# A change to a kernel

A Trainium2 kernel in Tile for eight cores. Each change is traced through the code before it is run; then its result is given, and at the end why.

## The reference

~~~python
import math
import jax, jax.numpy as jnp
from jax import lax
import numpy as np
D_MODEL = 2048
BATCH = 1
SEQ = 256
DEPTH = 1
HEAD_DIM = 64
N_Q_HEADS = 16
N_KV_HEADS = 4
Q_PER_KV = N_Q_HEADS // N_KV_HEADS
ATTN_WIDTH = N_Q_HEADS * HEAD_DIM
KV_WIDTH = N_KV_HEADS * HEAD_DIM
WINDOW = 128
BLOCK = 128
NUM_BUCKETS = 32
MAX_EXACT = NUM_BUCKETS // 2
MAX_DISTANCE = 128
CONV_CHANNELS = D_MODEL // 2
CONV_WIDTH = 31
D_FF = ((8 * D_MODEL + 3 * 256 - 1) // (3 * 256)) * 256
EPS = 1e-6
IN_SIZES = [ATTN_WIDTH, KV_WIDTH, KV_WIDTH, CONV_CHANNELS, CONV_CHANNELS, D_MODEL, D_MODEL]
IN_WIDTH = sum(IN_SIZES)
IN_SPLITS = [int(s) for s in np.cumsum(IN_SIZES)[:-1]]
N_MOD = 6
kernel_name = "hybrid_swa_sink_conformer_conv_gated_block"
def rms_norm(x, g):
    xf = x.astype(jnp.float32)
    y = xf * lax.rsqrt(jnp.mean(xf * xf, axis=-1, keepdims=True) + EPS)
    return (y * g.astype(jnp.float32)).astype(x.dtype)
def layer_norm(x, g, b):
    xf = x.astype(jnp.float32)
    mu = jnp.mean(xf, axis=-1, keepdims=True)
    var = jnp.mean(jnp.square(xf - mu), axis=-1, keepdims=True)
    y = (xf - mu) * lax.rsqrt(var + EPS)
    return (y * g.astype(jnp.float32) + b.astype(jnp.float32)).astype(x.dtype)
def t5_causal_bucket(dist):
    n = jnp.maximum(dist, 0)
    nf = jnp.maximum(n, 1).astype(jnp.float32)
    large = MAX_EXACT + (jnp.log(nf / MAX_EXACT) / math.log(MAX_DISTANCE / MAX_EXACT)
                         * (NUM_BUCKETS - MAX_EXACT)).astype(jnp.int32)
    large = jnp.minimum(large, NUM_BUCKETS - 1)
    return jnp.where(n < MAX_EXACT, n, large)
def sliding_window_attention(q, k, v, rel_bias, sinks, q_g, k_g):
    b_sz, s_len = q.shape[0], q.shape[1]
    nb = s_len // BLOCK
    q = rms_norm(q, q_g)
    k = rms_norm(k, k_g)
    qb = q.reshape(b_sz, nb, BLOCK, N_KV_HEADS, Q_PER_KV, HEAD_DIM)
    def band(t):
        tb = t.reshape(b_sz, nb, BLOCK, N_KV_HEADS, HEAD_DIM)
        prev = jnp.concatenate([jnp.zeros_like(tb[:, :1]), tb[:, :-1]], axis=1)
        return jnp.concatenate([prev, tb], axis=2)
    kw, vw = band(k), band(v)
    logits = jnp.einsum('bnqhgd,bnkhd->bnhgqk', qb, kw).astype(jnp.float32) * (HEAD_DIM ** -0.5)
    q_off = jnp.arange(BLOCK)
    k_off = jnp.arange(2 * BLOCK)
    dist = q_off[:, None] + BLOCK - k_off[None, :]
    bias = rel_bias.astype(jnp.float32)[t5_causal_bucket(dist)]
    bias = jnp.transpose(bias, (2, 0, 1)).reshape(N_KV_HEADS, Q_PER_KV, BLOCK, 2 * BLOCK)
    allowed = (dist >= 0) & (dist < WINDOW)
    real_key = (jnp.arange(nb)[:, None, None] > 0) | (k_off[None, None, :] >= BLOCK)
    mask = allowed[None] & real_key
    logits = jnp.where(mask[None, :, None, None], logits + bias, -jnp.inf)
    sink = sinks.astype(jnp.float32).reshape(N_KV_HEADS, Q_PER_KV)[None, None, :, :, None, None]
    m = jnp.maximum(jnp.max(logits, axis=-1, keepdims=True), sink)
    p = jnp.exp(logits - m)
    probs = p / (jnp.sum(p, axis=-1, keepdims=True) + jnp.exp(sink - m))
    out = jnp.einsum('bnhgqk,bnkhd->bnqhgd', probs.astype(v.dtype), vw)
    return out.reshape(b_sz, s_len, ATTN_WIDTH)
def conformer_conv(a, gate, conv_w, conv_b, ln_g, ln_b, w_out):
    u = a * jax.nn.sigmoid(gate)
    u = lax.conv_general_dilated(
        u, conv_w[:, None, :].astype(u.dtype), window_strides=(1,),
        padding=[(CONV_WIDTH - 1, 0)], dimension_numbers=('NWC', 'WIO', 'NWC'),
        feature_group_count=CONV_CHANNELS) + conv_b
    u = jax.nn.silu(layer_norm(u, ln_g, ln_b))
    return u @ w_out
def setup_float32(seed: int = 0) -> dict:
    key = jax.random.key(0)
    ks = jax.random.split(key, 24)
    nrm = lambda k, shape, s: jax.random.normal(k, shape, jnp.float32) * s
    d = D_MODEL
    return {
        "x": nrm(ks[0], (BATCH, SEQ, d), 1.0),
        "c": nrm(ks[1], (BATCH, d), 1.0),
        "w_ada": nrm(ks[2], (DEPTH, d, N_MOD * d), 0.5 * d ** -0.5),
        "b_ada": nrm(ks[3], (DEPTH, N_MOD * d), 0.02),
        "norm_mix_g": 1.0 + nrm(ks[4], (DEPTH, d), 0.02),
        "w_in": nrm(ks[5], (DEPTH, d, IN_WIDTH), d ** -0.5),
        "q_norm_g": 1.0 + nrm(ks[6], (DEPTH, HEAD_DIM), 0.02),
        "k_norm_g": 1.0 + nrm(ks[7], (DEPTH, HEAD_DIM), 0.02),
        "attn_sinks": nrm(ks[8], (DEPTH, N_Q_HEADS), 0.5),
        "rel_bias": nrm(ks[9], (NUM_BUCKETS, N_Q_HEADS), 0.5),
        "w_attn_out": nrm(ks[10], (DEPTH, ATTN_WIDTH, d), ATTN_WIDTH ** -0.5),
        "conv_w": nrm(ks[11], (DEPTH, CONV_WIDTH, CONV_CHANNELS), CONV_WIDTH ** -0.5),
        "conv_b": nrm(ks[12], (DEPTH, CONV_CHANNELS), 0.02),
        "conv_ln_g": 1.0 + nrm(ks[13], (DEPTH, CONV_CHANNELS), 0.02),
        "conv_ln_b": nrm(ks[14], (DEPTH, CONV_CHANNELS), 0.02),
        "w_conv_out": nrm(ks[15], (DEPTH, CONV_CHANNELS, d), CONV_CHANNELS ** -0.5),
        "w_mix_out": nrm(ks[16], (DEPTH, d, d), d ** -0.5),
        "norm_ffn_g": 1.0 + nrm(ks[17], (DEPTH, d), 0.02),
        "w_ffn_in": nrm(ks[18], (DEPTH, d, 2 * D_FF), d ** -0.5),
        "w_ffn_out": nrm(ks[19], (DEPTH, D_FF, d), D_FF ** -0.5),
    }
def reference_float32(x, c, w_ada, b_ada, norm_mix_g, w_in, q_norm_g, k_norm_g, attn_sinks, rel_bias,
              w_attn_out, conv_w, conv_b, conv_ln_g, conv_ln_b, w_conv_out, w_mix_out,
              norm_ffn_g, w_ffn_in, w_ffn_out):
    b_sz, s_len = x.shape[0], x.shape[1]
    c_act = jax.nn.silu(c)
    for l in range(DEPTH):
        mod = (c_act @ w_ada[l] + b_ada[l])[:, None, :]
        sh_m, sc_m, gt_m, sh_f, sc_f, gt_f = jnp.split(mod, N_MOD, axis=-1)
        h = rms_norm(x, norm_mix_g[l]) * (1.0 + sc_m) + sh_m
        q, k, v, ca, cb, g_attn, g_conv = jnp.split(h @ w_in[l], IN_SPLITS, axis=-1)
        q = q.reshape(b_sz, s_len, N_Q_HEADS, HEAD_DIM)
        k = k.reshape(b_sz, s_len, N_KV_HEADS, HEAD_DIM)
        v = v.reshape(b_sz, s_len, N_KV_HEADS, HEAD_DIM)
        y_attn = sliding_window_attention(q, k, v, rel_bias, attn_sinks[l],
                                          q_norm_g[l], k_norm_g[l]) @ w_attn_out[l]
        y_conv = conformer_conv(ca, cb, conv_w[l], conv_b[l], conv_ln_g[l], conv_ln_b[l],
                                w_conv_out[l])
        merged = jax.nn.sigmoid(g_attn) * y_attn + jax.nn.sigmoid(g_conv) * y_conv
        x = x + gt_m * (merged @ w_mix_out[l])
        h = rms_norm(x, norm_ffn_g[l]) * (1.0 + sc_f) + sh_f
        f_gate, f_up = jnp.split(h @ w_ffn_in[l], 2, axis=-1)
        x = x + gt_f * ((jax.nn.silu(f_gate) * f_up) @ w_ffn_out[l])
    return x
_drawn_inputs = setup_float32
def setup_float32(seed=0):
    import zlib
    import numpy as np
    out = dict(_drawn_inputs(seed))
    spreads = {}
    factors = {'b_ada': 2.994,
     'norm_mix_g': 8.0,
     'q_norm_g': 8.0,
     'k_norm_g': 8.0,
     'attn_sinks': 139.947,
     'rel_bias': 3.959,
     'conv_b': 8.0,
     'conv_ln_g': 29.52,
     'conv_ln_b': 30.882,
     'norm_ffn_g': 8.0}
    for name, (base, spread) in spreads.items():
        noise = np.random.default_rng([zlib.crc32(name.encode()), seed]).standard_normal(out[name].shape)
        drawn = base * np.exp(spread * noise) if base else spread * noise
        out[name] = __import__('jax').numpy.asarray(drawn.astype(out[name].dtype))
    for name, factor in factors.items():
        out[name] = (out[name] * factor).astype(out[name].dtype)
    return out
def setup_inputs():
    return {k: jnp.asarray(v).astype(jnp.bfloat16) for k, v in setup_float32(0).items()}
def reference(**inputs):
    out = reference_float32(**{k: v.astype(jnp.float32) for k, v in inputs.items()})
    return jax.tree.map(lambda v: v.astype(jnp.bfloat16), out)
~~~

## The kernel

This version passes the check below. Parts that the changes do not touch are left out, as marked.

~~~python
import math
import numpy as np
import ml_dtypes
import concourse.bass as bass
import concourse.tile as tile
from concourse import mybir
from concourse.kernels.custom_comms.operand import get_peer_info
from concourse.libnrt import PhysicalAddress
from concourse.replica_groups import get_cc_xor_peer_info, logical_to_physical_core_id
F32 = mybir.dt.float32
BF = mybir.dt.bfloat16
ACT = mybir.ActivationFunctionType
ALU = mybir.AluOpType
AX = mybir.AxisListType
ET = mybir.EngineType
D = 2048
NCORE = 8
FF = 5632
# ... lines 19 to 41 stand in the diff
    large = 16 + (np.log(nf / np.float32(16)) / np.float32(math.log(128 / 16)) * np.float32(16)).astype(np.int32)
    large = np.minimum(large, 31)
    return np.where(n < 16, n, large)
def _constants():
    ident = np.eye(128, dtype=np.float32)
    anti = ident[::-1]
    hot = np.zeros((128, 384), np.float32)
    bk = _buckets()
# ... lines 50 to 56 left out
def kernel(tc, ins, outs):
    nc = tc.nc
    out = outs[0]
    pe, dve, act, pool, sp = nc.tensor, nc.vector, nc.scalar, nc.gpsimd, nc.sync
# ... lines 61 to 64 left out
    with (
        tc.sbuf_pool(name="wp", bufs=1) as wp,
        tc.sbuf_pool(name="ap", bufs=1) as ap,
        tc.sbuf_pool(name="tp", bufs=2) as tp,
        tc.psum_pool(name="pp", bufs=6) as pp,
        tc.psum_pool(name="ps", bufs=2) as ps,
        tc.manual_schedule(engines={ET.PE, ET.Activation, ET.DVE, ET.SP, ET.Pool}),
    ):
        inflight = []
        depth = [4]
        def sp_after(ins_, prev, why):
            tc.add_manual_dep(
                ins_.ins, prev.ins.name,
                mybir.DependencyInfo(mybir.DependencyClass.Sync, mybir.DependencyReason.DATA),
                reason=why,
            )
        def stream(dst, src, after=None):
            ins_ = sp.dma_start(out=dst, in_=src)
            if after is not None:
                sp_after(ins_, after, "exchange first")
            if len(inflight) >= depth[0]:
                sp_after(ins_, inflight[-depth[0]], "stream depth")
            inflight.append(ins_)
# ... lines 88 to 95 stand in the diff
        P2 = ap.tile([34, 128], BF, name="P2")
        P3 = ap.tile([2, 128], BF, name="P3")
        act.dma_start(out=P1[0:16, :], in_=ins["c"].rearrange("o (k p) -> (o k) p", p=128))
        cb = ap.tile([128, 256], BF, name="cb")
        hotb = ap.tile([33, 384], BF, name="hotb")
# ... lines 101 to 111 stand in the diff
        onesf = ap.tile([128, 128], F32, name="onesf")
        dve.memset(onesf[:], 1.0)
        mhalf = ap.tile([128, 8], F32, name="mhalf")
        dve.memset(mhalf[:], -0.5)
        rinvb = ap.tile([128, 257], F32, name="rinvb")
        dve.memset(rinvb[:], 1.0)
        upad = ap.tile([128, 286], BF, name="upad")
        dve.memset(upad[:], 0.0)
        warm = ap.tile([128, 1], F32, name="warm")
        act.activation(warm[:], onesf[:, 0:1], ACT.Square)
        tg = ap.tile([128, 2, 512], F32, name="tg")
        st = ap.tile([128, 2, 2], F32, name="st")
        pool.dma_start(out=P2[0:31, :], in_=ins["conv_w"][0])
        pool.dma_start(out=P2[31:32, :], in_=ins["conv_b"][:, :])
        pool.dma_start(out=P2[32:33, :], in_=ins["conv_ln_g"][:, :])
        pool.dma_start(out=P2[33:34, :], in_=ins["conv_ln_b"][:, :])
# ... lines 128 to 130 left out
        for i, nm in enumerate(("q_norm_g", "k_norm_g")):
            for h in range(2):
                pool.dma_start(out=P3[i:i + 1, 64 * h:64 * h + 64], in_=ins[nm][:, :])
        def late_params():
            pool.dma_start(out=hotb[:], in_=cbf_d[0:33, 256:640])
            pool.dma_start(out=cb[:, 128:256], in_=cbf_d[:, 128:256])
            pool.dma_start(out=rb[0:32, :], in_=ins["rel_bias"][:, :], allow_slow_non_contiguous=True)
            pool.dma_start(out=snk[:], in_=ins["attn_sinks"][0:1, :].to_broadcast([128, 2]))
        cf = ap.tile([128, 128], F32, name="cf")
        xs = ap.tile([128, 2, 256], BF, name="xs")
        wada = {s: wp.tile([128, 16, 256], BF, name=f"wada{s}", offset=ada_off[s]) for s in (1, 0)}
        ada_src = ins["w_ada"][0]
# ... lines 143 to 149 stand in the diff
        wg = [wp.tile([128, 16, 256], BF, name=f"wg{i}", offset=45056 + 8192 * i) for i in range(2)]
        wco = wp.tile([128, 8, 256], BF, name="wco", offset=86016)
        wao = wp.tile([128, 8, 256], BF, name="wao", offset=90112)
        wmix = wp.tile([128, 16, 256], BF, name="wmix", offset=94208)
        win = ins["w_in"][0]
# ... lines 155 to 161 stand in the diff
        def half_rows(h, r0, rows, col, ncol):
            base = par * 1024 if h == 0 else 1024 - par * 1024
            return win[bass.ds(base + r0, rows), :][:, bass.ds(col, ncol)].rearrange("(k p) c -> p k c", p=128)
        for k4 in range(2):
            for j, c0 in enumerate((1536, 2560)):
                stream(wcab[:, 4 * k4:4 * k4 + 4, j, :], half_rows(0, 512 * k4, 512, pair * 256 + c0, 256))
        for k4 in range(2):
            stream(wqkv[:, 4 * k4:4 * k4 + 4, 0:256], half_rows(0, 512 * k4, 512, pair * 256, 256))
        for j, c0 in enumerate((1024, 1280)):
            stream(wqkv[:, :, 256 + 64 * j:320 + 64 * j], half_rows(0, 0, 1024, pair * 64 + c0, 64))
        for i, c0 in enumerate((3584, 5632)):
            for k4 in range(4):
                stream(wg[i][:, 4 * k4:4 * k4 + 4, :], half_rows(k4 // 2, 512 * (k4 % 2), 512, pid * 256 + c0, 256))
        def stream_mid():
            for s in (2, 4, 3):
                wada[s] = wp.tile([128, 16, 256], BF, name=f"wada{s}", offset=ada_off[s])
            for w, nm in ((wco, "w_conv_out"), (wao, "w_attn_out")):
                for k4 in range(2):
                    stream(w[:, 4 * k4:4 * k4 + 4, :], kview(ins[nm][0], 512 * k4, 512))
            load_ada(2)
            for k4 in range(4):
                stream(wmix[:, 4 * k4:4 * k4 + 4, :], kview(ins["w_mix_out"][0], 512 * k4, 512))
            load_ada(4)
            load_ada(3)
        def ffn_chunks(wfi_t, c0, cn):
            wfi = ins["w_ffn_in"][0]
# ... lines 188 to 194 stand in the diff
                after = None
        def stream_ffn_out():
            wfo = wp.tile([128, 6, 8, 256], BF, name="wfo", offset=45056)
            wfo_src = ins["w_ffn_out"][0].rearrange("(r f) c -> f r c", r=8)
            def rows(j):
                for r4 in range(2):
                    stream(wfo[:, j, 4 * r4:4 * r4 + 4, :], wfo_src[128 * j:128 * j + 128, 4 * r4:4 * r4 + 4, :])
            for j in (0, 1, 2):
                rows(j)
            stream(wfo[0:64, 5, :, :], wfo_src[640:704, :, :])
            wada[5] = wp.tile([128, 16, 256], BF, name="wada5", offset=ada_off[5])
            load_ada(5)
            rows(3)
# ... lines 208 to 214 stand in the diff
        h16 = [ap.tile([128, 8, 256], BF, name=f"h16{i}") for i in range(2)]
        sall = ap.tile([128, 8, 4], F32, name="sall")
        usend = ap.tile([128, 256], BF, name="usend")
        uall = ap.tile([128, 8, 256], BF, name="uall")
        asend = ap.tile([128, 256], BF, name="asend")
        aall = ap.tile([128, 8, 256], BF, name="aall")
        msend = [ap.tile([128, 2, 128], BF, name=f"msend{h}") for h in range(2)]
        mallb = ap.tile([128, 2, 8, 256], BF, name="mallb")
        mall = [mallb[:, t] for t in range(2)]
        x1send = [ap.tile([128, 2, 129 - t], BF, name=f"x1send{t}") for t in range(2)]
        x1all = [ap.tile([128, 8, 258 - 2 * t], BF, name=f"x1all{t}") for t in range(2)]
# ... lines 226 to 229 left out
        gsend = [ap.tile([128, 384 if j == 3 else 256], BF, name=f"gsend{j}") for j in range(5)]
        g35 = mallb[:].rearrange("p t r f -> p (t r f)")[:, 0:3072].rearrange("p (r f) -> p r f", r=8)
        gall = [h16[0][:], h16[1][:], uall[:], g35, aall[:]]
        osend = [ap.tile([128, 256], BF, name=f"osend{t}") for t in range(2)]
        oall = [x1all[t][:].rearrange("p r f -> p (r f)")[:, 0:2048].rearrange("p (r f) -> p r f", r=8) for t in range(2)]
        identb = cb[:, 0:128]
        antib = cb[:, 128:256]
        identf = cf[:, :]
# ... lines 238 to 244 stand in the diff
            def gather(o, i, pat):
                s = cc.sems[nsem[0]]
                nsem[0] += 1
                inc = cc.remote_dma_broadcast_einops(o, i, remote_sem=s, repeat=pat)
                cc.wait_inc(s, inc, acquire=[o])
            def swap(o, i):
                s = cc.sems[nsem[0]]
                nsem[0] += 1
                for arm in tc.SwitchCoreId([ET.Pool], n=128):
                    p = get_cc_xor_peer_info(arm.logical, 1)
                    cc.remote_dma(o, i, remote_sem=s, pid=p.peer_pid, routing_id=p.peer_routing_id, dma_engine_mask=p.peer_dma_mask)
                cc.wait_inc(s, 16, acquire=[o])
            def address(arm, r):
                lg = arm.logical - arm.logical % 8 + r
                return PhysicalAddress.from_phys(logical_to_physical_core_id(lg, 0), node_id=arm.pa.node_id)
            def collect(o, i):
                s = cc.sems[nsem[0]]
                nsem[0] += 1
                for arm in tc.SwitchCoreId([ET.Pool], n=128):
# ... lines 264 to 270 stand in the diff
            ms = ap.tile([128, 2], F32, name="ms")
            rin = ap.tile([128, 2], F32, name="rin")
            PT = ap.tile([128, 68], F32, name="PT")
            th = ap.tile([128, 16], F32, name="th")
            cact = ap.tile([128, 16], BF, name="cact")
            convw = ap.tile([128, 31], F32, name="convw")
            lnh = ap.tile([128, 2], F32, name="lnh")
            def taps(eng, j0, j1):
                for j in range(j0, j1):
                    if eng is act:
                        act.activation(diag[:, j, :], identb, ACT.Copy, scale=convw[:, j:j + 1])
# ... lines 282 to 338 stand in the diff
                    for k in range(16):
                        pe.matmul(pm[:, hf:hf + 1], wada[s][:, k, 128 * hf:128 * hf + 128], cact[:, k:k + 1],
                                  start=(k == 0), stop=(k == 15))
                return pm
            mods = ap.tile([128, 6, 2], F32, name="mods")
            def add_bias(s, pm):
                dve.tensor_tensor(mods[:, s, :], pm[:], PT[:, 16 + 2 * s:18 + 2 * s], op=ALU.add)
            def scale_of(dst, s, g0):
                dve.scalar_tensor_tensor(dst, mods[:, s, :], 1.0, PT[:, g0:g0 + 2], op0=ALU.add, op1=ALU.mult)
            late_params()
# ... lines 349 to 360 stand in the diff
            heat(5)
            pb = ps.tile([2, 384], F32, name="pb", tag="sm")
            pe.matmul(pb[:], rb[:], hotb[:], start=True, stop=True)
            brow = ap.tile([2, 384], BF, name="brow")
            dve.tensor_copy(brow[:], pb[:])
            pool.dma_start(out=fscr[:, :], in_=brow[:])
            taps(pool, 19, 31)
            bias = ap.tile([128, 2, 256], BF, name="bias")
            for h in range(2):
                v = fscr[h:h + 1, 0:1]
                toe = bass.AP(tensor=v.tensor, offset=v.offset, ap=[[1, 128], [1, 256]])
                pool.dma_start(out=bias[:, h, :], in_=toe)
            taps(dve, 16, 19)
            taps(act, 10, 12)
            dve.tensor_copy(cf[:], identb)
            pwarm = pp.tile([128, 512], F32, name="pwarm", tag="acc")
            for i in range(6):
# ... lines 378 to 391 stand in the diff
                for k in range(8):
                    for j in range(2):
                        pe.matmul(pc[j][:, blk, :], wcab[:, k, j, 128 * blk:128 * blk + 128], hT(k), start=(k == 0), stop=(k == 7))
            csend = tg[:, 0, :]
            act.copy(csend[:, 256:512], pc[1][:, bass.ds(1 - apar, 1), :].rearrange("p o f -> p (o f)"))
            dve.tensor_copy(csend[:, 0:256], pc[0][:, bass.ds(1 - vpar, 1), :].rearrange("p o f -> p (o f)"))
            swap(crecv[:], csend)
            pq = [pp.tile([128, 384], F32, name=f"pq{t}", tag="acc") for t in range(2)]
            qsend = tg[:, 1, :].rearrange("p (t f) -> p t f", t=2)
            qs = ap.tile([128, 2, 256], F32, name="qs")
            for t in range(2):
                for k in range(8):
                    pe.matmul(pq[t][:], hT(k)[:, 128 * t:128 * t + 128], wqkv[:, k, :], start=(k == 0), stop=(k == 7))
                act.copy(qsend[:, t, 0:128], pq[t][:, bass.ds(128 - apar * 128, 128)])
                act.copy(qsend[:, t, 128:256], pq[t][:, 256:384])
            swap(qrecv[:].rearrange("p t f -> p (t f)"), tg[:, 1, :])
            def qkv_sum(t):
                dve.tensor_tensor(qs[:, t, 0:128], pq[t][:, bass.ds(vpar * 128, 128)], qrecv[:, t, 0:128], op=ALU.add)
                dve.tensor_tensor(qs[:, t, 128:256], pq[t][:, 256:384], qrecv[:, t, 128:256], op=ALU.add)
            ptq = ps.tile([128, 2], BF, name="ptq", tag="sm")
            pe.transpose(ptq[:], P3[:], identb[0:2, 0:2])
            dve.tensor_copy(PT[:, 66:68], ptq[:])
            qg = ap.tile([128, 1], F32, name="qg")
            dve.tensor_scalar(qg[:], PT[:, 66:67], 0.125, None, op0=ALU.mult)
            kg = PT[:, 67:68]
# ... lines 417 to 419 left out
            dve.tensor_scalar(nsnf[:], snk[:], -1.0, None, op0=ALU.mult)
            xTp = ps.tile([128, 2, 256], BF, name="xTp", tag="sm")
            for kk in range(2):
                for t in range(2):
                    pe.transpose(xTp[:, kk, 128 * t:128 * t + 128], xs[:, t, 128 * kk:128 * kk + 128], identb)
            xT = ap.tile([128, 2, 256], F32, name="xT")
            act.copy(xT[:], xTp[:])
            pg = [pp.tile([128, 512], F32, name=f"pg{i}", tag="acc") for i in range(2)]
            def gate(i, q0, q1):
                for kk, k in [(q // 16, q % 16) for q in range(q0, q1)]:
                    pe.matmul(pg[i][:, 256 * kk:256 * kk + 256], wg[i][:, k, 128 * kk:128 * kk + 128], hT(k),
                              start=(k == 0), stop=(k == 15))
            def gate_tanh(i):
                act.activation(tg[:, i, :], pg[i][:], ACT.Tanh, scale=0.5)
            gate(0, 0, 12)
            cs = [ap.tile([128, 256], F32, name=f"cs{j}") for j in range(2)]
            for j in (1, 0):
                dve.tensor_tensor(cs[j][:], pc[j][:, bass.ds(vpar, 1), :].rearrange("p o f -> p (o f)"),
                                  crecv[:, 256 * j:256 * j + 256], op=ALU.add)
            tb = tp.tile([128, 256], F32, name="tb")
            act.activation(tb[:], cs[1][:], ACT.Tanh, scale=0.5)
            dve.scalar_tensor_tensor(upad[:, 30:286], tb[:], 1.0, cs[0][:], op0=ALU.add, op1=ALU.mult)
            pv = pp.tile([128, 256], F32, name="pv", tag="acc")
            acc = ap.tile([128, 256], F32, name="cacc")
            dve.tensor_scalar(acc[:], upad[:, 0:256], convw[:, 0:1], PT[:, 63:64], op0=ALU.mult, op1=ALU.add)
            for j in range(1, 4):
                dve.scalar_tensor_tensor(acc[:], upad[:, j:j + 256], convw[:, j:j + 1], acc[:], op0=ALU.mult, op1=ALU.add)
            for j in range(4, 31):
                pe.matmul(pv[:], diag[:, j, :], upad[:, j:j + 256], start=(j == 4), stop=(j == 30))
            wfi_t = wp.tile([128, 16, 2, 704], BF, name="wfi", offset=0)
# ... lines 450 to 455 left out
            def qk_stats(t):
                sq = tp.tile([128, 192], F32, name="sq")
                act.activation(sq[:], qs[:, t, 0:192], ACT.Square)
                dve.tensor_reduce(ssq[:, t, :], sq[:].rearrange("p (g d) -> p g d", d=64), axis=AX.X, op=ALU.add)
                dve.tensor_scalar(ssq[:, t, :], ssq[:, t, :], 1.0 / 64, EPS, op0=ALU.mult, op1=ALU.add)
                rsqrt_pool(rq[:, t, :], ssq[:, t, :], 3, "rq")
                act.copy(vb[:, t, :], qs[:, t, 192:256])
            def qk_scale(t):
                q_ = tp.tile([128, 256], F32, name="qk")
                dve.tensor_tensor(q_[:, 0:128].rearrange("p (h d) -> p h d", d=64), qs[:, t, 0:128].rearrange("p (h d) -> p h d", d=64),
                                  rq[:, t, 0:2].rearrange("p (h o) -> p h o", o=1).to_broadcast([128, 2, 64]), op=ALU.mult)
                dve.tensor_scalar(q_[:, 128:192], qs[:, t, 128:192], rq[:, t, 2:3], None, op0=ALU.mult)
# ... lines 468 to 473 left out
            dve.tensor_tensor(vs[:], pv[:], acc[:], op=ALU.add)
            vsb = ap.tile([128, 512], BF, name="vsb")
            dve.tensor_copy(vsb[:, 0:256], vs[:])
            act.activation(vsb[:, 256:512], vs[:], ACT.Square)
# ... lines 478 to 483 left out
            gather(sall[:], scol[:], "R p f -> S p R f")
# ... lines 485 to 489 left out
            for i, gn_ in ((1, kg), (0, qg[:])):
# ... lines 491 to 496 left out
                else:
                    dve.tensor_scalar(d_[:], pt[:], gn_, None, op0=ALU.mult)
# ... lines 499 to 503 left out
            dve.tensor_reduce(lcol[:], sall[:].rearrange("p r f -> p f r"), axis=AX.X, op=ALU.add)
            dve.tensor_scalar(lcol[:], lcol[:], 1.0 / 1024, None, op0=ALU.mult)
            lv = ap.tile([128, 4], F32, name="lv")
            dve.tensor_tensor(lv[:, 0:2], lcol[:, 0:2], lcol[:, 0:2], op=ALU.mult)
            dve.tensor_tensor(lv[:, 0:2], lcol[:, 2:4], lv[:, 0:2], op=ALU.subtract)
            dve.tensor_scalar(lv[:, 0:2], lv[:, 0:2], 0.0, EPS, op0=ALU.max, op1=ALU.add)
            lr = ap.tile([128, 4], F32, name="lr")
            rsqrt_pool(lr[:, 0:2], lv[:, 0:2], 2, "lr")
            sc = []
            for b in range(2):
                nk = 128 * (b + 1)
                s_ = [pp.tile([128, 256], F32, name=f"sc{b}{h}", tag="acc") for h in range(2)]
# ... lines 516 to 523 left out
            def softmax_exp(b):
                nk = 128 * (b + 1)
                u2 = slice(2 * b, 2 * b + 2)
                for h in range(2):
                    dve.tensor_reduce(mx[:, 0, 2 * b + h:2 * b + h + 1], sc[b][h][:, 0:nk], axis=AX.X, op=ALU.max)
                dve.scalar_tensor_tensor(mx[:, 1, u2], mx[:, 0, u2], -1.0, nsnf[:], op0=ALU.mult, op1=ALU.min)
                dve.tensor_tensor(mx[:, 2, u2], mx[:, 1, u2], snf[:], op=ALU.add)
                for h in range(2):
                    pr[b, h] = tp.tile([128, 256], F32, name="pr", bufs=4)
                    act.activation(pr[b, h][:, 0:nk], sc[b][h][:, 0:nk], ACT.Exp, bias=mx[:, 1, 2 * b + h:2 * b + h + 1],
                                   accum_out=mx[:, 3, 2 * b + h:2 * b + h + 1])
                act.activation(mx[:, 4, u2], mx[:, 2, u2], ACT.Exp)
            def softmax_scale(b):
                nk = 128 * (b + 1)
                u2 = slice(2 * b, 2 * b + 2)
                dve.tensor_tensor(mx[:, 3, u2], mx[:, 3, u2], mx[:, 4, u2], op=ALU.add)
                dve.reciprocal(mx[:, 0, u2], mx[:, 3, u2])
                for h in range(2):
                    prb[b, h] = tp.tile([128, 256], BF, name="prb", bufs=4)
                    dve.tensor_scalar(prb[b, h][:, 0:nk], pr[b, h][:, 0:nk], mx[:, 0, 2 * b + h:2 * b + h + 1], None, op0=ALU.mult)
            def prob_transpose(b):
                ptp2 = ps.tile([128, 2, 256], BF, name="ptp2", tag="sm")
                for h in range(2):
                    for i in range(b + 1):
                        pe.transpose(ptp2[:, h, 128 * i:128 * i + 128], prb[b, h][:, 128 * i:128 * i + 128], identb)
                prT[b] = tp.tile([128, 2, 256], BF, name="prT")
                dve.tensor_copy(prT[b][:, :, 0:128 * (b + 1)], ptp2[:, :, 0:128 * (b + 1)])
            softmax_exp(0)
            dve.scalar_tensor_tensor(lr[:, 2:4], lcol[:, 0:2], -1.0, lr[:, 0:2], op0=ALU.mult, op1=ALU.mult)
# ... lines 553 to 558 left out
            dve.tensor_tensor(z[:], vs[:], pln[:, 0:256], op=ALU.mult)
            dve.tensor_tensor(z[:], z[:], pln[:, 256:512], op=ALU.add)
            tz = ap.tile([128, 256], F32, name="tz")
            zb = ap.tile([128, 256], F32, name="zb")
            act.activation(tz[:], z[:], ACT.Tanh, bias=lnh[:, 1:2], scale=lnh[:, 0:1])
            act.activation(zb[:], z[:], ACT.Identity, bias=lnh[:, 1:2], scale=lnh[:, 0:1])
            softmax_scale(0)
            prob_transpose(0)
            dve.scalar_tensor_tensor(usend[:], tz[:], 1.0, zb[:], op0=ALU.add, op1=ALU.mult)
            gather(uall[:], usend[:], "R p f -> S p R f")
# ... lines 569 to 572 left out
            pa = pp.tile([128, 256], F32, name="pa", tag="acc")
# ... lines 574 to 578 left out
            last = act.copy(asend[:], pa[:])
            gather(aall[:], asend[:], "R p f -> S p R f")
# ... lines 581 to 584 left out
            dve.tensor_scalar(gt2[:], mods[:, 2, :], 0.5, None, op0=ALU.mult)
            tgr = tg[:].rearrange("p i (k t) -> p i k t", t=256)
            py = [pp.tile([128, 2, 2, 128], F32, name="py", tag="acc") for t in range(2)]
            mc = []
            def project(i, t, w, src):
                ts = slice(128 * t, 128 * t + 128)
                for kk in range(2):
                    for r in range(8):
                        pe.matmul(py[t][:, i, kk, :], w[:, r, 128 * kk:128 * kk + 128], src[:, r, ts], start=(r == 0), stop=(r == 7))
            for t in range(2):
                project(0, t, wco, uall)
                mc.append(tp.tile([128, 2, 128], F32, name="mc"))
                dve.scalar_tensor_tensor(mc[t][:], tgr[:, 1, :, 128 * t:128 * t + 128], 1.0, py[t][:, 0, :, :], op0=ALU.add, op1=ALU.mult)
            for t in range(2):
                project(1, t, wao, aall)
                mt = tp.tile([128, 2, 128], F32, name="mt")
                for kk in range(2):
                    dve.scalar_tensor_tensor(mt[:, kk, :], tgr[:, 0, kk, 128 * t:128 * t + 128], 1.0, py[t][:, 1, kk, :],
                                             op0=ALU.add, op1=ALU.mult)
                    last = dve.tensor_tensor(msend[t][:, kk, :], mt[:, kk, :], mc[t][:, kk, :], op=ALU.add)
                gather(mall[t], msend[t][:].rearrange("p k f -> p (k f)"), "R p f -> S p R f")
# ... lines 606 to 610 left out
            dve.tensor_tensor(gA[:], gt2[:], Af[:], op=ALU.mult)
            xTA = ap.tile([128, 2, 256], F32, name="xTA")
            for kk in range(2):
                act.activation(xTA[:, kk, :], xT[:, kk, :], ACT.Copy, scale=Af[:, kk:kk + 1])
            add_bias(3, modulation(3, "pm3"))
            dve.tensor_copy(x1send[0][:, :, 0:1], mods[:, 3, :].rearrange("p (k o) -> p k o", o=1))
            heat(6)
            x1 = ap.tile([128, 2, 256], F32, name="x1")
            x1n = ap.tile([128, 2, 256], F32, name="x1n")
            pm = []
            def mix(t):
                p_ = pp.tile([128, 2, 128], F32, name="pmix", tag="acc")
# ... lines 623 to 629 stand in the diff
                                                    op0=ALU.mult, op1=ALU.add)
                gather(x1all[t][:], x1send[t][:].rearrange("p k f -> p (k f)"), "R p f -> S p R f")
                pm.append(p_)
                feed(wfi1, (1, 8)[t], after=last)
            def residual(t):
                ts = slice(128 * t, 128 * t + 128)
                for kk in range(2):
                    dve.scalar_tensor_tensor(x1[:, kk, ts], pm[t][:, kk, :], gt2[:, kk:kk + 1], xT[:, kk, ts], op0=ALU.mult, op1=ALU.add)
                act.activation(sqx[:, :, ts], x1[:, :, ts], ACT.Square)
            def residual_rows(t):
                px = ps.tile([128, 256], F32, name="px", tag="sm")
                for kk in range(2):
                    pe.transpose(px[:, 128 * kk:128 * kk + 128], x1[:, kk, 128 * t:128 * t + 128], identf)
                act.copy(x1n[:, t, :], px[:])
# ... lines 644 to 649 left out
            def final_gate():
                pgt = ps.tile([128, 256], F32, name="pgt", tag="sm")
                for kk in range(2):
                    pe.matmul(pgt[:, 128 * kk:128 * kk + 128], mods[:, 5, kk:kk + 1].to_broadcast([128, 128]), identf, start=True, stop=True)
# ... lines 654 to 658 left out
            def second_norm():
                pr1 = ps.tile([128, 2], F32, name="pr1", tag="sm")
                for hf in range(2):
                    for kk in range(2):
                        pe.matmul(pr1[:, hf:hf + 1], sqx[:, kk, 128 * hf:128 * hf + 128], onesb[:], start=(kk == 0), stop=(kk == 1))
                dve.tensor_copy(r1col[:], pr1[:])
                gather(r1all[:], r1col[:], "R p f -> S p R f")
            def second_norm_scale():
                r1c = ap.tile([128, 4], F32, name="r1c")
                dve.tensor_reduce(r1c[:, 0:2], r1all[:].rearrange("p r f -> p f r"), axis=AX.X, op=ALU.add)
                dve.tensor_scalar(r1c[:, 0:2], r1c[:, 0:2], 1.0 / D, EPS, op0=ALU.mult, op1=ALU.add)
                rsqrt_pool(r1c[:, 2:4], r1c[:, 0:2], 2, "r1c")
# ... lines 671 to 674 left out
            def scaled(p_):
                n_ = tp.tile([128, 258], F32, name="fn", bufs=4)
                dve.tensor_tensor(n_[:, 0:257], p_[:], rinvb[:], op=ALU.mult)
                return n_
            def activate(j, gn, un, n):
                sg = tp.tile([128, 256], F32, name="sg")
                act.activation(sg[0:n, :], gn[0:n, 1:257], ACT.Silu, bias=gn[0:n, 0:1])
                if j == 5:
                    for t in range(2):
                        dve.scalar_tensor_tensor(gsend[3][64 * t:64 * t + 64, 256:384], un[64:128, 1 + 128 * t:129 + 128 * t], un[64:128, 0:1],
                                                 sg[0:64, 128 * t:128 * t + 128], op0=ALU.add, op1=ALU.mult)
                    return
                dve.scalar_tensor_tensor(gsend[j][:, 0:256], un[:, 1:257], un[:, 0:1], sg[:], op0=ALU.add, op1=ALU.mult)
                gather(gall[j], gsend[j][:], "R p f -> S p R f")
            def ffn_group(js):
                acc = {}
                for j in js:
                    for i in range(2 if j < 5 else 1):
                        acc[j, i] = pp.tile([128, 257], F32, name="pf", tag="acc")
                def mm(j, i, t, k):
                    kk = k % 2
                    w_ = 129 - t
                    cs_ = slice(129 * t, 129 * t + w_)
                    rhs = x1all[t][:, k // 2, w_ * kk:w_ * kk + w_]
                    if j < 5:
                        pe.matmul(acc[j, i][:, cs_], wfi_t[:, k, i, 128 * j:128 * j + 128], rhs, start=(k == 0), stop=(k == 15))
                    else:
                        for q in range(2):
                            pe.matmul(acc[j, 0][64 * q:64 * q + 64, cs_], wfi_t[:, k, q, 640:704], rhs, start=(k == 0), stop=(k == 15))
                for k in range(16):
                    for j, i in acc:
# ... lines 706 to 712 left out
                for j in js:
# ... lines 714 to 719 left out
                    if j < 5:
                        gn = scaled(acc[j, 0])
                        un = scaled(acc[j, 1])
                        activate(j, gn, un, 128)
                    else:
                        gn = scaled(acc[j, 0])
# ... lines 726 to 728 left out
            act.copy(wfo[64:128, 5, :, :], wfo[0:64, 5, :, :])
            po = [pp.tile([128, 256], F32, name=f"po{t}", tag="acc") for t in range(2)]
# ... lines 731 to 746 left out
            def fin(t):
                fe = tp.tile([128, 256], F32, name="fe")
                dve.tensor_tensor(fe[:], po[t][:], gtb[:], op=ALU.mult)
                dve.tensor_tensor(osend[t][:], fe[:], x1n[:, t, :], op=ALU.add)
# ... lines 751 to 754 left out
        for t in range(2):
            (act, sp)[t].dma_start(out=out[0, 128 * t:128 * t + 128, :], in_=oall[t].rearrange("p r f -> p (r f)"))
~~~

## The check

Each version is built for the chip and then run in the instruction-level simulator with its race detector on. The run must end, and the outputs must be finite and agree with the reference within bounds. A version can fail by a data race, a semaphore race, a deadlock, NaN or inf, wrong values, a read of memory that it has not written, or a refusal by the build. The simulator fills memory that was never written with NaN and refuses most reads of bytes that still belong to an earlier tile. Tile gives a tile its slot at its first write; tiles of one tag take their slots in the order in which the code first writes them, while other ready work may be reordered; a deadlock over slots is found when the kernel is built.

## Change 1, to the kernel above

~~~diff
--- before.py
+++ after.py
@@ -19,23 +19,28 @@
 FS = FF // NCORE
 EPS = 1e-6
 ALL8 = ("core_a", "core_b", "hbm")
+OWN = ("hbm", "core_a", "core_b")
 NEG = -1e30
 def input_shard_spec():
     last2 = (None, ALL8)
+    own2, own3 = (None, OWN), (None, None, OWN)
     return {
-        "norm_mix_g": last2,
-        "norm_ffn_g": last2,
+        "x": (None, None, "hbm"),
+        "norm_mix_g": own2,
+        "norm_ffn_g": own2,
         "attn_sinks": last2,
         "rel_bias": last2,
         "conv_w": (None, None, ALL8),
         "conv_b": last2,
         "conv_ln_g": last2,
         "conv_ln_b": last2,
-        "w_attn_out": (None, None, ALL8),
-        "w_conv_out": (None, None, ALL8),
-        "w_mix_out": (None, None, ALL8),
-        "w_ffn_out": (None, None, ALL8),
+        "w_attn_out": own3,
+        "w_conv_out": own3,
+        "w_mix_out": own3,
+        "w_ffn_out": own3,
     }
+def block_of(r):
+    return (r & 1) * 4 + (r >> 1)
 def _buckets():
     n = np.arange(128)
     nf = np.maximum(n, 1).astype(np.float32)
@@ -88,8 +93,8 @@
         def kview(src, rows0, rows):
             return src[rows0:rows0 + rows, :].rearrange("(k p) c -> p k c", p=128)
         ada_off = {1: 0, 0: 8192, 2: 61440, 4: 69632, 3: 77824, 5: 69632}
-        xf = wp.tile([128, 2, 2048], BF, name="xf", offset=77824)
-        xnT = wp.tile([128, 16, 256], BF, name="xnT", offset=61440)
+        xf = wp.tile([128, 2, 1024], BF, name="xf", offset=77824)
+        xnT = wp.tile([128, 8, 256], BF, name="xnT", offset=61440)
         xsrc = ins["x"][0].rearrange("(t p) c -> t p c", p=128)
         P1 = ap.tile([20, 128], BF, name="P1")
         PB = ap.tile([12, 128], BF, name="PB")
@@ -101,11 +106,11 @@
         act.dma_start(out=cb[:, 0:128], in_=cbf_d[:, 0:128])
         act.dma_start(out=P1[16:18, :], in_=ins["norm_mix_g"].rearrange("o (k p) -> (o k) p", p=128))
         act.dma_start(out=P1[18:20, :], in_=ins["norm_ffn_g"].rearrange("o (k p) -> (o k) p", p=128))
-        sp.dma_start(out=xf[:, 0, 0:1024], in_=xsrc[0, :, 0:1024])
-        sp.dma_start(out=xf[:, 0, 1024:2048], in_=xsrc[0, :, 1024:2048])
-        sp.dma_start(out=xf[:, 1, :], in_=xsrc[1])
+        for t in range(2):
+            sp.dma_start(out=xf[:, t, :], in_=xsrc[t])
         pid = sp.partition_id()
         par = pid % 2
+        own = par * 4 + pid // 2
         apar = act.partition_id() % 2
         vpar = dve.partition_id() % 2
         ppid = pool.partition_id()
@@ -143,7 +148,7 @@
         def load_ada(s):
             for k4 in range(4):
                 stream(wada[s][:, 4 * k4:4 * k4 + 4, :],
-                       kview(ada_src[:, bass.ds(pid * 256 + s * D, 256)], 512 * k4, 512))
+                       kview(ada_src[:, bass.ds(own * 256 + s * D, 256)], 512 * k4, 512))
         wcab = wp.tile([128, 8, 2, 256], BF, name="wcab", offset=16384)
         wqkv = wp.tile([128, 8, 384], BF, name="wqkv", offset=24576)
         diag = wp.tile([128, 31, 128], BF, name="diag", offset=32768)
@@ -155,7 +160,7 @@
         load_ada(1)
         sp.dma_start(
             out=PB[:],
-            in_=ins["b_ada"].rearrange("o (s d) -> (o s) d", s=6)[:, bass.ds(pid * 256, 256)].rearrange("s (h p) -> s h p", p=128),
+            in_=ins["b_ada"].rearrange("o (s d) -> (o s) d", s=6)[:, bass.ds(own * 256, 256)].rearrange("s (h p) -> s h p", p=128),
         )
         load_ada(0)
         pair = pid // 2
@@ -188,7 +193,7 @@
             for k2 in range(8):
                 for i in range(2):
                     yield (wfi_t[:, 2 * k2:2 * k2 + 2, i, c0:c0 + cn],
-                           kview(wfi[:, bass.ds(pid * FS + (i * FF + c0), cn)], 256 * k2, 256))
+                           kview(wfi[:, bass.ds(pid * FS + (i * FF + c0), cn)], 256 * block_of(k2), 256))
         def feed(chunks, n, after=None):
             for _ in range(n):
                 stream(*next(chunks), after=after)
@@ -208,7 +213,9 @@
             rows(4)
             return wfo
         ab = ap.tile([128, 4], F32, name="ab")
-        abp = ap.tile([128, 8, 4], F32, name="abp")
+        abp = ap.tile([128, 4, 4], F32, name="abp")
+        ssum = ap.tile([128, 2], F32, name="ssum")
+        srecv = ap.tile([128, 2], F32, name="srecv")
         crecv = ap.tile([128, 512], F32, name="crecv")
         qrecv = ap.tile([128, 2, 256], F32, name="qrecv")
         aball = ap.tile([128, 8, 4], F32, name="aball")
@@ -238,7 +245,7 @@
         pool.memset(onesb[:], 1.0)
         def rsqrt_pool(dst, src, n, nm):
             pool.tensor_tensor(dst, src, mhalf[:, 0:n], op=ALU.pow)
-        shared = [aball[:], crecv[:], qrecv[:], h16[0][:], h16[1][:], sall[:], uall[:], aall[:], mallb[:], x1all[0][:], x1all[1][:],
+        shared = [aball[:], srecv[:], crecv[:], qrecv[:], h16[0][:], h16[1][:], sall[:], uall[:], aall[:], mallb[:], x1all[0][:], x1all[1][:],
                   r1all[:]]
         with tc.collective(replica_groups=groups, shared_outs=shared, sems=20) as cc:
             nsem = [0]
@@ -264,7 +271,7 @@
                     r = arm.logical % 8
                     root = address(arm, 0)
                     p = get_peer_info(arm.pa, root)
-                    cc.remote_dma(o[:, r, :], i, remote_sem=s, pid=p.peer_pid, routing_id=p.peer_routing_id, dma_engine_mask=p.peer_dma_mask)
+                    cc.remote_dma(o[:, block_of(r), :], i, remote_sem=s, pid=p.peer_pid, routing_id=p.peer_routing_id, dma_engine_mask=p.peer_dma_mask)
                     if r == 0:
                         inc = sum(bin(get_peer_info(address(arm, q), root).peer_dma_mask).count("1") for q in range(8))
                         cc.wait_inc(s, inc, acquire=[o])
@@ -282,57 +289,48 @@
                     else:
                         eng.tensor_scalar(diag[:, j, :], identb, convw[:, j:j + 1], None, op0=ALU.mult)
             def row_stats(t):
-                act.activation(tg[:].rearrange("p i f -> p (i f)"), xf[:, t, 0:1024], ACT.Square, accum_out=st[:, t, 0:1])
-                jd = tp.tile([128, 1024], BF, name="junk", bufs=1)
-                dve.scalar_tensor_tensor(jd[:], xf[:, t, 1024:2048], 1.0, xf[:, t, 1024:2048], op0=ALU.mult, op1=ALU.mult,
+                act.activation(tg[:, 0, :], xf[:, t, 0:512], ACT.Square, accum_out=st[:, t, 0:1])
+                jd = tp.tile([128, 512], BF, name="junk", bufs=1)
+                dve.scalar_tensor_tensor(jd[:], xf[:, t, 512:1024], 1.0, xf[:, t, 512:1024], op0=ALU.mult, op1=ALU.mult,
                                          accum_out=st[:, t, 1:2])
-            def row_scale(t):
-                dve.tensor_tensor(ms[:, t:t + 1], st[:, t, 0:1], st[:, t, 1:2], op=ALU.add)
-                dve.tensor_scalar(ms[:, t:t + 1], ms[:, t:t + 1], 1.0 / D, EPS, op0=ALU.mult, op1=ALU.add)
-                rsqrt_pool(rin[:, t:t + 1], ms[:, t:t + 1], 1, "rin")
             def normalise(t):
-                for q in range(2):
-                    hs = slice(1024 * q, 1024 * q + 1024)
-                    dve.tensor_scalar(xf[:, t, hs], xf[:, t, hs], rin[:, t:t + 1], None, op0=ALU.mult)
+                dve.tensor_scalar(xf[:, t, :], xf[:, t, :], rin[:, t:t + 1], None, op0=ALU.mult)
             def transpose_x(t):
-                for q in range(2):
-                    tq = pp.tile([128, 8, 128], BF, name="tq", tag="acc")
-                    for k in range(8):
-                        pe.transpose(tq[:, k, :], xf[:, t, 128 * (8 * q + k):128 * (8 * q + k) + 128], identb)
-                    if q == 0:
-                        dve.tensor_copy(xnT[:, bass.ds(vpar * 8, 8), 128 * t:128 * t + 128], tq[:])
-                    else:
-                        act.copy(xnT[:, bass.ds(8 - apar * 8, 8), 128 * t:128 * t + 128], tq[:])
+                tq = pp.tile([128, 8, 128], BF, name="tq", tag="acc")
+                for k in range(8):
+                    pe.transpose(tq[:, k, :], xf[:, t, 128 * k:128 * k + 128], identb)
+                dve.tensor_copy(xnT[:, 0:4, 128 * t:128 * t + 128], tq[:, 0:4, :])
+                act.copy(xnT[:, 4:8, 128 * t:128 * t + 128], tq[:, 4:8, :])
             def heat(n):
                 scratch = pp.tile([128, 256], F32, name="heat", tag="acc")
                 for _ in range(n):
                     pe.matmul(scratch[:], upad[:, 0:128], upad[:, 0:256], start=True, stop=True)
             heat(16)
             def own_slice(t):
-                pool.tensor_copy(xs[:, t, :], xf[:, t, bass.ds(ppid * 256, 256)])
+                pool.tensor_copy(xs[:, t, :], xf[:, t, bass.ds((ppid // 2) * 256, 256)])
+            row_stats(0)
+            row_stats(1)
+            dve.tensor_tensor(ssum[:], st[:, :, 0], st[:, :, 1], op=ALU.add)
+            swap(srecv[:], ssum[:])
             own_slice(0)
-            row_stats(0)
-            row_scale(0)
             own_slice(1)
             ptp = ps.tile([128, 20], BF, name="ptp", tag="sm")
             pe.transpose(ptp[:], P1[:], identb[0:20, 0:20])
             dve.tensor_copy(PT[:, 0:16], ptp[:, 0:16])
             dve.tensor_copy(PT[:, 28:32], ptp[:, 16:20])
             heat(13)
-            row_stats(1)
             act.activation(th[:], PT[:, 0:16], ACT.Tanh, scale=0.5)
-            normalise(0)
-            row_scale(1)
             dve.scalar_tensor_tensor(th[:], th[:], 1.0, PT[:, 0:16], op0=ALU.add, op1=ALU.mult)
             dve.tensor_scalar(cact[:], th[:], 0.5, None, op0=ALU.mult)
             ptp2 = ps.tile([128, 34], BF, name="ptpb", tag="sm")
             pe.transpose(ptp2[:], P2[:], identb[0:34, 0:34])
             dve.tensor_copy(PT[:, 32:66], ptp2[:])
             dve.tensor_scalar(convw[:], PT[:, 32:63], 0.5, None, op0=ALU.mult)
-            normalise(1)
+            dve.tensor_scalar(lnh[:], PT[:, 64:66], 0.5, None, op0=ALU.mult)
             taps(act, 4, 7)
-            transpose_x(0)
-            dve.tensor_scalar(lnh[:], PT[:, 64:66], 0.5, None, op0=ALU.mult)
+            dve.tensor_tensor(ms[:], ssum[:], srecv[:], op=ALU.add)
+            dve.tensor_scalar(ms[:], ms[:], 1.0 / D, EPS, op0=ALU.mult, op1=ALU.add)
+            rsqrt_pool(rin[:], ms[:], 2, "rin")
             def modulation(s, nm):
                 pm = ps.tile([128, 2], F32, name=nm, tag="sm")
                 for hf in range(2):
@@ -349,12 +347,15 @@
             pm1 = modulation(1, "pm1")
             ptb = ps.tile([128, 12], BF, name="ptb", tag="sm")
             pe.transpose(ptb[:], PB[:], identb[0:12, 0:12])
+            for t in range(2):
+                normalise(t)
             dve.tensor_copy(PT[:, 16:28], ptb[:])
             add_bias(1, pm1)
             scale_of(ab[:, 0:2], 1, 28)
+            for t in range(2):
+                transpose_x(t)
             taps(dve, 12, 16)
             taps(act, 7, 10)
-            transpose_x(1)
             pm0 = modulation(0, "pm0")
             dve.tensor_tensor(ab[:, 2:4], pm0[:], PT[:, 16:18], op=ALU.add)
             gather(aball[:], ab[:], "R p f -> S p R f")
@@ -378,14 +379,15 @@
                 pe.matmul(pwarm[:], upad[:, 0:128], xnT[:, 0:2, :].rearrange("p k t -> p (k t)"), start=True, stop=True)
             def hT(k):
                 return h16[k // 8][:, k % 8, :]
-            dve.tensor_copy(abp[:, 0:4, :], aball[:, bass.ds(vpar * 4, 4), :])
-            dve.tensor_copy(abp[:, 4:8, :], aball[:, bass.ds(4 - vpar * 4, 4), :])
-            for k in range(16):
+            dve.tensor_copy(abp[:].rearrange("p (o q) f -> p o q f", o=1),
+                            aball[:].rearrange("p (q h) f -> p h q f", h=2)[:, bass.ds(vpar, 1), :, :])
+            for k in range(8):
                 sc_, sh_ = abp[:, k // 2, k % 2:k % 2 + 1], abp[:, k // 2, 2 + k % 2:3 + k % 2]
                 if k % 3 == 2:
                     act.activation(hT(k), xnT[:, k, :], ACT.Identity, bias=sh_, scale=sc_)
                 else:
                     dve.tensor_scalar(hT(k), xnT[:, k, :], sc_, sh_, op0=ALU.mult, op1=ALU.add)
+            swap(h16[1][:].rearrange("p k t -> p (k t)"), h16[0][:].rearrange("p k t -> p (k t)"))
             stream_mid()
             pc = [pp.tile([128, 2, 256], F32, name=f"pc{j}", tag="acc") for j in range(2)]
             for blk in range(2):
@@ -623,7 +625,7 @@
                 ts = slice(128 * t, 128 * t + 128)
                 for kk in range(2):
                     for k in range(16):
-                        pe.matmul(p_[:, kk, :], wmix[:, k, 128 * kk:128 * kk + 128], mall[t][:, k // 2, 128 * (k % 2):128 * (k % 2) + 128],
+                        pe.matmul(p_[:, kk, :], wmix[:, 2 * block_of(k // 2) + k % 2, 128 * kk:128 * kk + 128], mall[t][:, k // 2, 128 * (k % 2):128 * (k % 2) + 128],
                                   start=(k == 0), stop=(k == 15))
                 for kk in range(2):
                     last = dve.scalar_tensor_tensor(x1send[t][:, kk, 1 - t:129 - t], p_[:, kk, :], gA[:, kk:kk + 1], xTA[:, kk, ts],
~~~

### Trace

1. The diff, hunk by hunk.
 - Spec: `OWN`, `own2`, `own3`. `x` is sharded on "hbm"; the norm gains and the columns of four output weights are sharded on `OWN`. `block_of` is added.
 - `xf` becomes [128,2,1024] and `xnT` [128,8,256], at the same offsets.
 - Loads: two `xf` DMAs; `own` is computed on SP.
 - `w_ada` and `b_ada` columns move from `pid*256` to `own*256`.
 - FFN input row blocks become `256 * block_of(k2)`.
 - `abp` shrinks to 4 blocks; `ssum`, `srecv` are added; `srecv[:]` joins `shared`.
 - `collect` writes `o[:, block_of(r), :]`.
 - Statistics, normalisation and transposes work on one half; `swap(srecv[:], ssum[:])` is added.
 - Normalise and transposes move behind `pm1` and `ptb`.
 - `abp` is filled by a strided copy; `h16[0]` is built in 8 steps, `h16[1]` comes by `swap`.
 - `wmix` index becomes `2 * block_of(k // 2) + k % 2`.

2. Which block of D does a rank hold? `ALL8` lists core_a, core_b, hbm, so rank r has hbm = r & 1 as its last digit. `OWN` puts hbm first, so the index is (r & 1)*4 + (r >> 1), which is `block_of(r)`. For r = 0..7 it gives 0, 4, 1, 5, 2, 6, 3, 7. On SP, `own = par * 4 + pid // 2` is the same number. For rank 5: par 1, 4 + 2 = 6. The ordering closes.

3. Does the x half agree? Rank 5 holds columns 1024..2047; its block 6 starts at 1536, local 512. `bass.ds((ppid // 2) * 256, 256)` gives 2*256 = 512. The largest slice is 768 + 256 = 1024, inside `xf`. This closes on `own_slice`.

4. Statistics. ACT sums columns 0:512 into `st[:, t, 0:1]`, DVE sums 512:1024 into `st[:, t, 1:2]`. `ssum` adds both for each t, and `ms = (ssum + srecv)/D + EPS` covers 2048 columns. `srecv` is written by the peer (xor 1, the other half), and `cc.wait_inc(s, 16, acquire=[o])` orders it before the DVE read. Both peers send before waiting, so Pool does not block in a cycle. Pool then does the slices and `rsqrt_pool`; DVE reaches `ms` without needing a later Pool result. `xf` is read by `own_slice` before `normalise` overwrites it, since `normalise` needs `rin`, issued on Pool after the slices, and Tile carries the tile dependence.

5. Can the moved work stall a slot? PE issues `pm1`, then `ptb`, then the `tq` transposes. DVE runs `normalise`, the `ptb` copy, `add_bias`, `scale_of`. `normalise` needs only `rin` and `xf`. `pm0` takes an "sm" slot from `ptb` after its copy into `PT`, which waits on nothing behind `pm0`. Each `tq` is 8*128*2 = 2048 bytes, one bank. DVE and ACT both read it, and Tile orders same-bank accesses by two engines. No cycle appears.

6. Is `abp` right? `"p (q h) f -> p h q f"` with h = `vpar` picks ranks vpar, 2+vpar, 4+vpar, 6+vpar. For vpar = 1 these are 1, 3, 5, 7, blocks 4, 5, 6, 7, in the order of the local half. Both copy sides have shape [128,1,4,4]. For k = 7 the read is `abp[:, 3, 1:2]` and `abp[:, 3, 3:4]`: rank 7, second 128 columns, scale and shift. This closes.

7. The h swap. `h16[0]` gets k = 0..7, all written before the send by Tile's dependence. `h16[1]` is received from the peer and acquired. `half_rows(h=1)` starts at `1024 - par * 1024`, the peer's rows, so `hT(k)` for k = 8..15 meets matching weight rows. Convolution and qkv use only k = 0..7 and exchange partial sums, as before.
 Could a later gather overwrite `h16[0]` while it is still being sent? `gather(gall[j], ...)` follows several all-rank exchanges, each of which the peer's Pool reaches after its own wait for this swap. That wait needs this transfer landed, so the source has been read.

8. Are there enough semaphores? The printed exchanges are aball, crecv, qrecv, sall, uall, aall, two mall, two x1all, r1all and five gall: 16. Two additions make 18. The calls of `collect` are left out; two of them would make 20, the declared `sems=20`. The printed lines show no overrun.

9. Do consumers of D-blocks agree? `w_attn_out`, `w_conv_out`, `w_mix_out` and `w_ffn_out` now carry column block `block_of(r)`. Their rows stay in natural order: `uall` and `aall` slot r hold channels and heads of rank r, unchanged.
 `mall` slot r holds merged block `block_of(r)`; the `wmix` index for k = 2 is 2*4 + 0 = 8, row 1024, block 4, correct for rank 1. FFN: `x1all` slot 1 is block 4, and chunk k2 = 1 loads rows 256*4 into k = 2, 3, correct. `collect` puts rank 1 at block 4. The shift, scale and gate from `w_ada` use `own`. All of these agree with step 2.

10. What multiplies y_attn and y_conv? `project(0, t, wco, uall)` and `project(1, t, wao, aall)` give `py` for output columns of block `block_of(pid)`. The gates are `tgr[:, 1]` and `tgr[:, 0]`, the tanh of `pg[i]`, computed with `wg[i]`. Is `wg` loaded for the same block? Its stream is printed and not in the diff: `half_rows(k4 // 2, 512 * (k4 % 2), 512, pid * 256 + c0, 256)`, with c0 = 3584 and 5632.
 Could `w_in` be sharded so that this becomes right? The spec has no entry for it. The offsets are those of the full tensor: 1024 + 256 + 256 + 1024 + 1024 = 3584, plus 2048 = 5632. `pid` is not reassigned in the diff's SP lines. So rank 1 loads gate columns 256..511 while its `wao` and `wco` hold columns 1024..1279.

11. Rank by rank: pid 0 and 7 have `block_of(pid) == pid`; ranks 1 to 6 do not. Six of eight blocks of merged are therefore sigmoid(gate of another block) times y. `msend` carries them into `mall`, and the `wmix` product treats them as correct, so every column of the mix result is affected.

12. Is the size visible? `norm_mix_g` is scaled by 8, so gate logits are several units wide and the sigmoids are often near 0 or 1; a wrong column often swaps one for the other. `conv_ln_g` is near 29, so y_conv is large. The result enters x through `gt_m`, then the second norm and the FFN. The deviation is far above bfloat16 rounding. All values stay finite, and shapes and writes are legal.

13. Remaining legality. The new Pool copies are SBUF to SBUF. PSUM is read only by DVE and ACT. The largest `w_ada` slice ends at 7*256 + 5*2048 + 256 = 12288, exactly the width. Every new buffer is written before it is read.

14. Weighing. Ordering, slots, bounds and first writes close in steps 3 to 9 and 13. One fault stands and is certain on every schedule: the gate weights stay at column block `pid` while everything they multiply moved to `block_of(pid)`. The forecast is a run that ends with finite but wrong outputs.

Verdict before the run: it gives wrong values (chance of passing: 4 in 100).

### Result

The version gave wrong values.

~~~text
AssertionError: relative error 9.940784e-01 > 2e-2
assert 0.9940783796441021 < 0.02
~~~

## Trying a fix

Steps 10 and 11 find this fault. The message's 9.940784e-01 against 2e-2 is a finished run whose gates `wg` still sit at column block `pid`, while `wco` and `wao` hold `block_of(pid)`. The stream needs `own`; no other printed column load has the slip.

~~~diff
--- before.py
+++ after.py
@@ -177,5 +177,5 @@
         for i, c0 in enumerate((3584, 5632)):
             for k4 in range(4):
-                stream(wg[i][:, 4 * k4:4 * k4 + 4, :], half_rows(k4 // 2, 512 * (k4 % 2), 512, pid * 256 + c0, 256))
+                stream(wg[i][:, 4 * k4:4 * k4 + 4, :], half_rows(k4 // 2, 512 * (k4 % 2), 512, own * 256 + c0, 256))
         def stream_mid():
             for s in (2, 4, 3):
~~~

`own` is defined on SP before this stream and equals `block_of(pid)`, so gates and projections cover the same columns. The largest slice ends at 7 * 256 + 5632 + 256 = 7680, the width of `w_in`. DMA count, shapes and space stay the same. The remaining risk is a second value fault in a left-out line; the printed consumers of D blocks agree, so a pass is likely. Chance of passing: 88 in 100.

The patched version passed the check.

The pass confirms that the gate stream was the whole of what the check saw. It cures the fault and gives up nothing of the change: no wait is added, and the other moved column blocks stay where the change put them. The printed code shows no other place to mend. The pass also bears out the `block_of` indices in `collect`, the FFN chunks and `wmix`, within the check's bounds; the patched version was not run on a chip.

## Why change 1 failed

The rule comes from the code: the factors of an elementwise product must cover the same columns. Before the change, `pid` and the `ALL8` sharding named the same block, and that protected the gate line. `w_in` has no entry in `input_shard_spec`, so only the slice written in the kernel can follow `OWN`. How much each rank adds to the error was not run. A chip would be harmed too: the code itself requests the wrong columns.

The trace in hindsight. Steps 10 and 11 decided it, by following the undiffed `wg` stream to its product with `py`; the offsets and the six mismatched ranks hold when recounted.

Step 7 is false in "each of which the peer's Pool reaches after its own wait for this swap": `cc.wait_inc` executes nothing on Pool by default and holds later accesses to the acquired buffer. What orders the later writes into `h16[0]` is data: the peer's gate matmuls read `h16[1]`, then `msend`, `mall`, `x1send` and the FFN follow. Step 4's "Both peers send before waiting" presumes the same Pool wait.

Step 8 rested on the left-out `collect` calls; the patched version, which leaves `sems=20` alone, built and passed, so the count suffices.

To carry over. When a change permutes which column block each core owns, check every slice indexed by the core id, including those the diff leaves alone, against every tensor it is combined with, by product or by sum.
